# A change to a kernel

A Trainium2 kernel in Tile for eight cores. Each change is traced through the code before it is run; then its result is given, and at the end why.

## The inputs

From the reference program:

~~~python
D_MODEL = 1024
BATCH = 1
SEQ = 1024
DEPTH = 1
CHUNK = 64
Q_BLOCK = 128
DA_HEADS = 8
DA_HEAD_DIM = D_MODEL // (2 * DA_HEADS)
DA_WIDTH = DA_HEADS * 2 * DA_HEAD_DIM
ML_HEADS = 8
ML_WIDTH = D_MODEL
ML_HEAD_DIM = ML_WIDTH // ML_HEADS
CONV_K = 4
N_BUCKETS = 32
MAX_DISTANCE = 128
NORM_EPS = 1e-6
SUBLN_EPS = 1e-5
HEAD_LN_EPS = 1e-5
NEG_INF = -1e30
IN_SIZES = (DA_WIDTH, DA_WIDTH, DA_WIDTH, DA_WIDTH,
            ML_WIDTH, ML_WIDTH, ML_WIDTH, ML_WIDTH, ML_WIDTH,
            ML_HEADS, ML_HEADS, D_MODEL, D_MODEL)
D_IN = 4 * DA_WIDTH + 5 * ML_WIDTH + 2 * ML_HEADS + 2 * D_MODEL
kernel_name = "hybrid_diffattn_mlstm_gated_block"
_drawn_inputs = setup_float32
def setup_float32(seed: int = 0) -> dict:
    key = jax.random.key(0)
    ks = jax.random.split(key, 18)
    b_if = jnp.stack([
        _normal(ks[8], (DEPTH, ML_HEADS), 0.1),
        jnp.linspace(3.0, 6.0, ML_HEADS, dtype=jnp.float32)[None, :] + _normal(ks[9], (DEPTH, ML_HEADS), 0.1),
    ], axis=1)
    return {
        "x": _normal(ks[0], (BATCH, SEQ, D_MODEL), 1.0),
        "norm_w": 1.0 + _normal(ks[1], (DEPTH, D_MODEL), 0.02),
        "w_in": _normal(ks[2], (DEPTH, D_MODEL, D_IN), D_MODEL ** -0.5),
        "lam": _normal(ks[3], (DEPTH, 4, DA_HEAD_DIM), 0.1),
        "subln_w": 1.0 + _normal(ks[4], (DEPTH, 2 * DA_HEAD_DIM), 0.02),
        "rel_bias": _normal(ks[5], (N_BUCKETS, DA_HEADS), 0.1),
        "conv_w": _normal(ks[6], (DEPTH, 2, CONV_K, ML_WIDTH), CONV_K ** -0.5),
        "conv_b": _normal(ks[7], (DEPTH, 2, ML_WIDTH), 0.02),
        "b_if": b_if,
        "mh_w": 1.0 + _normal(ks[10], (DEPTH, ML_WIDTH), 0.02),
        "b_gate": _normal(ks[11], (DEPTH, 2, D_MODEL), 0.02),
        "w_pa": _normal(ks[12], (DEPTH, DA_WIDTH, D_MODEL), DA_WIDTH ** -0.5),
        "w_pm": _normal(ks[13], (DEPTH, ML_WIDTH, D_MODEL), ML_WIDTH ** -0.5),
        "w_out": _normal(ks[14], (DEPTH, D_MODEL, D_MODEL), D_MODEL ** -0.5),
        "norm_final": 1.0 + _normal(ks[15], (D_MODEL,), 0.02),
    }
def setup_float32(seed=0):
    import zlib
    import numpy as np
    out = dict(_drawn_inputs(seed))
    spreads = {}
    factors = {'norm_w': 4.098,
     'lam': 8.0,
     'subln_w': 28.683,
     'rel_bias': 3.353,
     'conv_b': 64.0,
     'mh_w': 37.419,
     'b_gate': 8.0,
     'norm_final': 8.171}
    for name, (base, spread) in spreads.items():
        noise = np.random.default_rng([zlib.crc32(name.encode()), seed]).standard_normal(out[name].shape)
        drawn = base * np.exp(spread * noise) if base else spread * noise
        out[name] = jnp.asarray(drawn.astype(out[name].dtype))
    for name, factor in factors.items():
        out[name] = (out[name] * factor).astype(out[name].dtype)
    return out
def setup_inputs():
    return {k: jnp.asarray(v).astype(jnp.bfloat16) for k, v in setup_float32(0).items()}
~~~

## The kernel

This version passes the check below. Parts that the changes do not touch are left out, as marked.

~~~python
import math
import ml_dtypes
import numpy as np
import concourse.bass as bass
from concourse import mybir
from concourse.kernels.custom_comms.mesh import tile_mesh_allgather_device, tile_mesh_alltoall_device
ALL = ("core_a", "core_b", "hbm")
GROUPS = [list(range(8))]
BF = mybir.dt.bfloat16
F16 = mybir.dt.float16
F32 = mybir.dt.float32
ALU = mybir.AluOpType
# ... lines 13 to 49 left out
def kernel(tc, ins, outs):
# ... lines 51 to 61 left out
    with es:
        cp = es.enter_context(tc.sbuf_pool(name="cp", bufs=1))
        wk = es.enter_context(tc.sbuf_pool(name="wk", bufs=2))
        sm = es.enter_context(tc.sbuf_pool(name="sm", bufs=3))
        dp = es.enter_context(tc.tile_pool(name="dp", bufs=1, space=bass.MemoryType.DRAM))
        pL = es.enter_context(tc.psum_pool(name="pL", bufs=2))
        pP = es.enter_context(tc.psum_pool(name="pP", bufs=2))
        pT = es.enter_context(tc.psum_pool(name="pT", bufs=2))
        es.enter_context(tc.manual_schedule(engines={mybir.EngineType.SP}))
        xr = x[0].rearrange("(b p) d -> p b d", p=128)
        wr = w_in[0].rearrange("(k p) c -> p k c", p=128)
        xb = [cp.tile([128, 4, 1024], BF, name="xb0")]
        xs1 = cp.tile([64, 1024], BF, name="xs1")
        W = {}
        for n in ("daq", "dak", "mlq", "mlk", "daz", "mlo"):
            W[n] = cp.tile([128, 8, 128], BF, name="w_" + n, tag="w_" + n)
        wv = cp.tile([128, 8, 272], BF, name="wv", tag="wv")
        cb = cp.tile([128, 256], BF, name="cb")
        oh_t = cp.tile([32, 384], BF, name="oh_t")
        e16 = cp.tile([128, 128], F16, name="e16")
        cf = cp.tile([128, 512], F32, name="cf")
        ident, J, oh = cb[:, 0:128], cb[:, 128:256], oh_t[:]
        id32, tri32, nmask, pair = cf[:, 0:128], cf[:, 128:256], cf[:, 256:384], cf[:, 384:512]
        ET = mybir.EngineType
        wm = cp.tile([128, 512], BF, name="wm", tag="yos")
# ... lines 87 to 99 left out
        nc.sync.dma_start(out=xb[0][:, 0:1, :], in_=xr[:, 0:1, :])
# ... lines 101 to 104 left out
        nc.sync.dma_start(out=xb[0][:, 1:2, :], in_=xr[:, 1:2, :])
        sv = cp.tile([22, 128], BF, name="sv")
        nc.scalar.dma_start(out=sv[0:8, :], in_=ins["norm_w"][0].rearrange("(k p) -> k p", p=128))
        nc.sync.dma_start(out=xb[0][:, 2:4, :], in_=xr[:, 2:4, :])
# ... lines 109 to 112 left out
        nc.sync.dma_start(out=xs1[:], in_=x[0, bass.ds(512 + pid * 64, 64), :])
        def wload(dst, sec_off):
            nc.sync.dma_start(out=dst, in_=wr[:, :, bass.ds(sec_off + pid * 128, 128)])
        wload(W["daq"][:], 0)
        wload(W["dak"][:], 1024)
        tp = pP.tile([1, 384], F32, tag="proj")
# ... lines 119 to 124 left out
        wload(wv[:, :, 0:128], 2048)
        nc.sync.dma_start(out=td[:], in_=ts[:])
        wload(wv[:, :, 128:256], 6144)
        nc.sync.dma_start(out=wv[:, :, 256:272], in_=wr[:, :, 9216:9232])
# ... lines 129 to 132 left out
        wload(W["daz"][:], 3072)
# ... lines 134 to 138 left out
        wload(W["mlq"][:], 4096)
# ... lines 140 to 144 left out
        wload(W["mlk"][:], 5120)
        wload(W["mlo"][:], 7168)
        W["mlz"] = cp.tile([128, 8, 128], BF, name="w_mlz", tag="w_mlz")
        wload(W["mlz"][:], 8192)
# ... lines 149 to 157 left out
            cs_ = slice(512 * c2, 512 * c2 + 512)
            nc.sync.dma_start(out=nfb[ps_, :], in_=ins["norm_final"][cs_].partition_broadcast(64))
            for h in range(2):
                nc.sync.dma_start(out=xo[ps_, h, :], in_=x[0, bass.ds(h * 512 + pid * 64, 64), cs_])
        svp = pT.tile([128, 22], BF, tag="tr")
        nc.tensor.transpose(svp[:, 0:8], sv[0:8, :], ident[0:8, 0:8])
        svt = cp.tile([128, 8], F32, name="svt")
        nc.vector.tensor_copy(out=svt[:], in_=svp[:, 0:8])
        nwb = svt[:].unsqueeze(2).broadcast_to([128, 8, 128])
        xT = cp.tile([128, 8, 512], F16, name="xT")
        x1m = cp.tile([128, 8, 64], F16, name="x1m")
        x1 = cp.tile([128, 8, 512], F16, name="x1")
        x1v = x1[:].rearrange("p k (R r) -> p k R r", r=64)
        ss = cp.tile([128, 8], F32, name="ss")
        rs = cp.tile([128, 8], F32, name="rs")
        def x_sq(b):
            junk = wk.tile([128, 1024], BF, tag="aT")
            nc.scalar.activation(out=junk[:], in_=xb[0][:, b, :], func=ACT.Square, accum_out=ss[:, b:b + 1])
            nc.gpsimd.tensor_scalar(out=rs[:, b:b + 1], in0=ss[:, b:b + 1], scalar1=1.0 / 1024, scalar2=1e-6, op0=ALU.mult, op1=ALU.add)
            nc.gpsimd.tensor_tensor(out=rs[:, b:b + 1], in0=rs[:, b:b + 1], in1=nh[:, 0:1], op=ALU.pow)
        dgs = cp.tile([128, 5, 128], F16, name="dgs")
        def x_dg(b):
            nc.vector.tensor_scalar(out=dgs[:, b, :], in0=e16[:], scalar1=rs[:, b:b + 1], scalar2=None, op0=ALU.mult)
        def x_tr(b):
            tr = pL.tile([128, 8, 128], F32, tag="L", name="xt%d" % b)
            for k in range(8):
                nc.tensor.matmul(tr[:, k, :], lhsT=xb[0][:, b, k * 128:(k + 1) * 128], rhs=dgs[:, b, :], start=True, stop=True)
            return tr[:]
        def x_out(b, tr):
            nc.vector.tensor_tensor(out=xT[:, :, b * 128:(b + 1) * 128], in0=tr, in1=nwb, op=ALU.mult)
        def x1_sq():
            junk = wk.tile([128, 1024], BF, tag="aT")
            nc.scalar.activation(out=junk[0:64, :], in_=xs1[:], func=ACT.Square, accum_out=ss[0:64, 4:5])
            nc.gpsimd.tensor_scalar(out=rs[0:64, 4:5], in0=ss[0:64, 4:5], scalar1=1.0 / 1024, scalar2=1e-6, op0=ALU.mult, op1=ALU.add)
            nc.gpsimd.tensor_tensor(out=rs[0:64, 4:5], in0=rs[0:64, 4:5], in1=nh[0:64, 0:1], op=ALU.pow)
            nc.vector.tensor_scalar(out=dgs[0:64, 4, 0:64], in0=e16[0:64, 0:64], scalar1=rs[0:64, 4:5], scalar2=None, op0=ALU.mult)
        def x1_tr():
            tr = pT.tile([128, 8, 64], F32, tag="tr", name="xt4")
            for k in range(8):
                nc.tensor.matmul(tr[:, k, :], lhsT=xs1[:, k * 128:(k + 1) * 128], rhs=dgs[0:64, 4, 0:64], start=True, stop=True)
            nc.vector.tensor_tensor(out=x1m[:], in0=tr[:], in1=svt[:].unsqueeze(2).broadcast_to([128, 8, 64]), op=ALU.mult)
        def xcols(k, lo, hi):
            if lo < 512:
                return xT[:, k, lo:hi]
            return x1[:, k, lo - 512:hi - 512]
        PIN = {ET.Pool, ET.DVE, ET.Activation, ET.PE}
        with tc.manual_schedule(engines=PIN):
# ... lines 205 to 221 left out
        def projT(wt, half):
            ps = pP.tile([128, 512], F32, tag="proj")
            for k in range(8):
                nc.tensor.matmul(ps[:], lhsT=wt[:, k, :], rhs=xcols(k, half * 512, half * 512 + 512), start=(k == 0), stop=(k == 7))
            return ps
        HS = [slice(0, 512), slice(512, 1024)]
        qT = cp.tile([128, 1024], F16, name="qT")
        kT = cp.tile([128, 1024], F16, name="kT")
        vda = cp.tile([128, 8, 128], BF, name="vda")
        vml = cp.tile([128, 8, 129], BF, name="vml")
        nc.gpsimd.memset(vml[:, :, 128:129], 1.0)
        ifr = cp.tile([128, 8, 16], F32, name="ifr")
        def proj_qk(hf):
            pq = pP.tile([128, 512], F32, tag="proj", name="pq%d" % hf)
            pk = pP.tile([128, 512], F32, tag="proj", name="pk%d" % hf)
            pcs = (slice(0, 128), slice(128, 256), slice(256, 512)) if hf == 0 else (slice(0, 512),)
            for cs in pcs:
                xs = slice(512 * hf + cs.start, 512 * hf + cs.stop)
                for n, ps in (("daq", pq), ("dak", pk)):
                    for k in range(8):
                        nc.tensor.matmul(ps[:, cs], lhsT=W[n][:, k, :], rhs=xcols(k, xs.start, xs.stop), start=(k == 0), stop=(k == 7))
            nc.scalar.mul(qT[:, HS[hf]], pq[:], 0.125)
            nc.vector.tensor_copy(out=kT[:, HS[hf]], in_=pk[:])
        def proj_q(hf):
            pq = projT(W["daq"], hf)
            nc.scalar.mul(qT[:, HS[hf]], pq[:], 0.125)
        def proj_k(hf):
            pk = projT(W["dak"], hf)
            nc.vector.tensor_copy(out=kT[:, HS[hf]], in_=pk[:])
        def proj_v(hf, lo=0, hi=4):
            for b in range(4 * hf + lo, 4 * hf + hi):
                ps = pP.tile([128, 272], F32, tag="proj")
# ... lines 254 to 261 stand in the diff
            if ps is None:
                ps = projT(W[wname], hf)
            th = wk.tile([128, 512], F32, tag="th")
            nc.scalar.activation(out=th[:], in_=ps[:], func=ACT.Tanh, scale=0.5)
            nc.vector.scalar_tensor_tensor(out=sz[:, HS[hf]], in0=th[:], scalar=1.0, in1=ps[:], op0=ALU.add, op1=ALU.mult)
        with tc.manual_schedule(engines=PIN):
# ... lines 268 to 272 left out
            nc.vector.tensor_reduce(out=ls[:], in_=lp[:], axis=AX.X, op=ALU.add)
# ... lines 274 to 279 left out
        sw_ = cp.tile([128, 22], F32, name="sw_")
        nc.vector.tensor_copy(out=sw_[:], in_=svq[:])
        subw = cp.tile([128, 1], F32, name="subw")
        nc.gpsimd.tensor_scalar(out=subw[:], in0=sw_[:, 8:9], scalar1=0.4, scalar2=0.0, op0=ALU.mult, op1=ALU.add)
        mhw = cp.tile([128, 1], F32, name="mhw")
        nc.gpsimd.tensor_scalar(out=mhw[:], in0=sw_[:, 9:10], scalar1=0.25, scalar2=0.0, op0=ALU.mult, op1=ALU.add)
        hcb = cp.tile([128, 2], F32, name="hcb")
        nc.gpsimd.tensor_scalar(out=hcb[:], in0=sw_[:, 20:22], scalar1=0.5, scalar2=0.0, op0=ALU.mult, op1=ALU.add)
        hbg = cp.tile([128, 2], F32, name="hbg")
        nc.gpsimd.tensor_scalar(out=hbg[:], in0=sw_[:, 10:12], scalar1=0.5, scalar2=0.0, op0=ALU.mult, op1=ALU.add)
        yaT = cp.tile([128, 8, 128], BF, name="yaT")
        ssA = cp.tile([128, 8], F32, name="ssA")
        la = cp.tile([128, 8], F32, name="la")
        yos = {}
        def da_block(i):
# ... lines 295 to 301 left out
            for c0 in range(0, nk, 512):
                cw = min(512, nk - c0)
                for p in range(2):
                    pr = slice(64 * p, 64 * p + 64)
                    nc.tensor.matmul(Ls[p][:, c0:c0 + cw], lhsT=qT[pr, i * 128:(i + 1) * 128], rhs=kT[pr, c0:c0 + cw], start=True, stop=False, skip_group_check=True)
# ... lines 307 to 313 left out
            for p in range(2):
                if i >= 4:
                    nc.vector.tensor_reduce(out=nm[:, p:p + 1], in_=Ls[p][:, 0:nk], axis=AX.X, op=ALU.max, negate=True)
                pt = wk.tile([128, 1024], BF, tag="P%d" % p)
                l1 = sm.tile([128, 1], F32, tag="l1")
                lt = la[:, i:i + 1] if p == 0 else l1[:]
                nc.scalar.activation(out=pt[:, 0:nk], in_=Ls[p][:, 0:nk], func=ACT.Exp, bias=nm[:, p:p + 1], accum_out=lt)
                P.append(pt)
                l.append(lt)
            yield
# ... lines 324 to 326 left out
            at = wk.tile([128, 1024], BF, tag="attn")
            nc.vector.scalar_tensor_tensor(out=at[:, 0:nk], in0=P[1][:, 0:nk], scalar=cc[:, 0:1], in1=P[0][:, 0:nk], op0=ALU.mult, op1=ALU.add)
            yield
# ... lines 330 to 332 left out
            aT = wk.tile([128, 8, 128], BF, tag="aT")
            nc.scalar.copy(out=aT[:, 0:i + 1, :], in_=tr[:, 0:i + 1, :])
            yield
            yo = pT.tile([128, 128], F32, tag="tr")
            for kb in range(i + 1):
                nc.tensor.matmul(yo[:], lhsT=aT[:, kb, :], rhs=vda[:, kb, :], start=(kb == 0), stop=(kb == i))
            jk = wk.tile([128, 128], BF, tag="jk")
            nc.scalar.activation(out=jk[:], in_=yo[:], func=ACT.Square, accum_out=ssA[:, i:i + 1])
            if i % 4 == 0:
                yos[i // 4] = cp.tile([128, 4, 128], F32, name="yos%d" % (i // 4), tag="yos")
            nc.scalar.copy(out=yos[i // 4][:, i % 4, :], in_=yo[:])
        def da_norm(b0, nb):
            bsl, j0 = slice(b0, b0 + nb), b0 % 4
            el = sm.tile([128, 4], F32, tag="el")
            nc.vector.scalar_tensor_tensor(out=el[:, 0:nb], in0=la[:, bsl], scalar=1.28e-3, in1=la[:, bsl], op0=ALU.mult, op1=ALU.mult)
            nc.vector.tensor_tensor(out=el[:, 0:nb], in0=el[:, 0:nb], in1=ssA[:, bsl], op=ALU.add)
            nc.vector.tensor_scalar(out=el[:, 0:nb], in0=el[:, 0:nb], scalar1=1.0 / 128, scalar2=None, op0=ALU.mult)
            nc.gpsimd.tensor_tensor(out=el[:, 0:nb], in0=el[:, 0:nb], in1=nh[:, 0:nb], op=ALU.pow)
            yield
            yt = pT.tile([128, 4, 128], BF, tag="tr")
            for j in range(nb):
                yn = wk.tile([128, 128], BF, tag="yn")
                nc.scalar.activation(out=yn[:], in_=yos[b0 // 4][:, j0 + j, :], func=ACT.Copy, scale=el[:, j:j + 1])
                nc.tensor.transpose(yt[:, j, :], yn[:], ident)
            nc.vector.scalar_tensor_tensor(out=yaT[:, bsl, :], in0=yt[:, 0:nb, :], scalar=subw[:, 0:1], in1=szA[:, b0 * 128:(b0 + nb) * 128].rearrange("p (b t) -> p b t", t=128), op0=ALU.mult, op1=ALU.mult)
        def exchange(src, w, dt, nm):
            dst = cp.tile([128, 8, w], dt, name=nm)
            tile_mesh_alltoall_device(tc, dst[:], src, replica_groups=GROUPS, stream=nm)
            return dst
        yaR, ymR, gR = {}, {}, {}
        G = {}
        def ml_gates():
            ifb = cp.tile([128, 8, 16], F32, name="ifb")
            nc.gpsimd.tensor_tensor(out=ifb[:], in0=ifr[:], in1=bif[:].unsqueeze(1).broadcast_to([128, 8, 16]), op=ALU.add)
            nc.gpsimd.tensor_tensor(out=ifb[:], in0=ifb[:], in1=selt[:].unsqueeze(1).broadcast_to([128, 8, 16]), op=ALU.mult)
            g2 = cp.tile([128, 8, 2], F32, name="g2")
            nc.vector.tensor_reduce(out=g2[:], in_=ifb[:].rearrange("p b (g h) -> p b g h", g=2), axis=AX.X, op=ALU.add)
            ig, fg = g2[:, :, 0], g2[:, :, 1]
            ab = cp.tile([128, 8], F32, name="ab")
# ... lines 372 to 377 stand in the diff
            zz = cp.tile([128, 8], F32, name="zz")
            nc.gpsimd.memset(zz[:], 0.0)
            nc.gpsimd.memset(lfx[:, 0:1], 0.0)
            nc.vector.tensor_tensor_scan(out=lfx[:, 1:8], data0=lf[:, 0:7], data1=zz[:, 0:7], initial=0.0, op0=ALU.add, op1=ALU.add)
            ones32 = cp.tile([128, 128], F32, name="ones32")
            nc.gpsimd.memset(ones32[:], 1.0)
            Bp = pT.tile([128, 8], F32, tag="tr")
            nc.tensor.matmul(Bp[:], lhsT=tri32, rhs=lf[:], start=True, stop=False)
            nc.tensor.matmul(Bp[:], lhsT=ones32[:], rhs=lfx[:], start=False, stop=True)
            Bs = cp.tile([128, 8], F32, name="Bs")
            nc.vector.tensor_copy(out=Bs[:], in_=Bp[:])
            a_ = cp.tile([128, 8], F32, name="a_")
            nc.vector.tensor_tensor(out=a_[:], in0=ig, in1=Bs[:], op=ALU.subtract)
            ah = cp.tile([128, 3, 8], BF, name="ah")
            ar = cp.tile([128, 2, 8], F32, name="ar")
            nc.vector.tensor_copy(out=ah[:, 0, :], in_=a_[:])
            nc.vector.tensor_tensor(out=ar[:, 0, :], in0=a_[:], in1=ah[:, 0, :], op=ALU.subtract)
            nc.vector.tensor_copy(out=ah[:, 1, :], in_=ar[:, 0, :])
            nc.vector.tensor_tensor(out=ar[:, 1, :], in0=ar[:, 0, :], in1=ah[:, 1, :], op=ALU.subtract)
            nc.vector.tensor_copy(out=ah[:, 2, :], in_=ar[:, 1, :])
            G.update(Bs=Bs, a_=a_, ah=ah)
        def ml_gates2():
            Bs, a_, ah = G["Bs"], G["a_"], G["ah"]
            zb = cp.tile([128, 512], BF, name="zb")
            nc.gpsimd.memset(zb[:], 0.0)
            Mbc = cp.tile([128, 1024], F32, name="Mbc")
            for hf in range(2):
                ap_ = pL.tile([128, 4, 128], F32, tag="L", name="ap%d" % hf)
                for b in range(4):
# ... lines 407 to 412 stand in the diff
                nc.tensor.transpose(Mcp[:, b:b + 1], Mr[:, b * 128:(b + 1) * 128], id32[0:1, 0:1])
            emt = cp.tile([128, 8], F32, name="emt")
            nc.vector.tensor_tensor(out=emt[:], in0=Mcp[:], in1=Bs[:], op=ALU.add)
            nc.scalar.activation(out=emt[:], in_=emt[:], func=ACT.Exp, scale=-1.0)
            Mb3 = Mbc[:].rearrange("p (b t) -> p b t", t=128)
            ac = cp.tile([128, 8], F32, name="ac")
            nc.gpsimd.tensor_scalar(out=ac[:], in0=a_[:], scalar1=1.0, scalar2=math.log(0.25 * 128 ** -0.5), op0=ALU.mult, op1=ALU.add)
            wsx = cp.tile([128, 8], F32, name="wsx")
            nc.gpsimd.tensor_tensor(out=wsx[:], in0=ac[:], in1=Mb3[:, :, 127], op=ALU.subtract)
            nc.scalar.activation(out=wsx[:], in_=wsx[:], func=ACT.Exp)
            dec = cp.tile([128, 8], F32, name="dec")
            nc.gpsimd.tensor_tensor(out=dec[:, 1:8], in0=Mb3[:, 0:7, 127], in1=Mb3[:, 1:8, 127], op=ALU.subtract)
            nc.scalar.activation(out=dec[:, 1:8], in_=dec[:, 1:8], func=ACT.Exp)
            Mm = cp.tile([128, 8, 128], F32, name="Mm", tag="Mm")
            for hf in range(2):
                nc.gpsimd.tensor_tensor(out=Mm[:, 4 * hf:4 * hf + 4, :], in0=Mb3[:, 4 * hf:4 * hf + 4, :], in1=nmask.unsqueeze(1).broadcast_to([128, 4, 128]), op=ALU.add)
            G.update(emt=emt, Mb3=Mb3, ac=ac, wsx=wsx, dec=dec, Mm=Mm)
        raws = {n: cp.tile([128, 1027], F16, name="raw" + n) for n in ("mlq", "mlk")}
        sil = {n: cp.tile([128, 1024], BF, name="sil" + n) for n in ("mlq", "mlk")}
        for n in raws:
            nc.gpsimd.memset(raws[n][:, 0:3], 0.0)
        cbr = cp.tile([1, 256], BF, name="cbr")
        for j in range(2):
            nc.sync.dma_start(out=cbr[:, j * 128:(j + 1) * 128], in_=ins["conv_b"][0, j:j + 1, :])
        ones1 = cp.tile([1, 512], BF, name="ones1")
        nc.gpsimd.memset(ones1[:], 1.0)
# ... lines 439 to 479 stand in the diff
        kw = cp.tile([128, 8, 128], BF, name="kw")
        qe = cp.tile([128, 8, 128], BF, name="qe")
        we = cp.tile([128, 8, 128], BF, name="we")
        sw = we
        oz = szM
        Cs = cp.tile([128, 129], F32, name="Cs")
        ymT = cp.tile([128, 8, 128], BF, name="ymT")
        carry = {}
        def ml_front(hf):
            mq, mk = sil["mlq"], sil["mlk"]
            bl = list(range(4 * hf, 4 * hf + 4))
            bsl = slice(4 * hf, 4 * hf + 4)
            Mb3 = G["Mb3"]
            for b in bl:
# ... lines 494 to 499 stand in the diff
            nc.vector.tensor_tensor(out=kw[:, bsl, :], in0=tr[:], in1=G["wsx"][:, bsl].unsqueeze(2).broadcast_to([128, 4, 128]), op=ALU.mult)
            sp = pT.tile([128, 4, 128], F32, tag="tr")
            for j, b in enumerate(bl):
                bs = slice(b * 128, (b + 1) * 128)
                nc.tensor.matmul(sp[:, j, :], lhsT=mk[:, bs], rhs=mq[:, bs], start=True, stop=True)
            nc.vector.tensor_tensor(out=sw[:, bsl, :], in0=sp[:], in1=we[:, bsl, :], op=ALU.mult)
            lo = max(1, 4 * hf)
# ... lines 507 to 514 stand in the diff
        def ml_chunks(hf):
            hs = cp.tile([128, 4, 129], F32, name="hs%d" % hf, tag="hs")
            bst = cp.tile([128, 4, 6], F32, name="bst%d" % hf)
            mv = cp.tile([128, 4, 2], F32, name="mv%d" % hf)
            bsl = slice(4 * hf, 4 * hf + 4)
            for j in range(4):
                b = 4 * hf + j
                pr_, tg = (pT, "tr") if hf == 0 else (pL, "L")
                hp = pr_.tile([128, 129], F32, tag=tg, name="hp%d" % b)
                nc.tensor.matmul(hp[:], lhsT=sw[:, b, :], rhs=vml[:, b, :], start=True, stop=(b == 0))
                if b > 0:
                    nc.tensor.matmul(hp[:], lhsT=qe[:, b, :], rhs=carry["C"][:], start=False, stop=True)
                if b < 7:
                    up = pr_.tile([128, 129], F32, tag=tg, name="up%d" % b)
                    nc.tensor.matmul(up[:], lhsT=kw[:, b, :], rhs=vml[:, b, :], start=True, stop=True)
                    if b == 0:
                        nc.vector.tensor_copy(out=Cs[:], in_=up[:])
                    else:
                        nc.vector.scalar_tensor_tensor(out=Cs[:], in0=Cs[:], scalar=G["dec"][:, b:b + 1], in1=up[:], op0=ALU.mult, op1=ALU.add)
                    Cb = wk.tile([128, 129], BF, tag="Cb")
                    nc.vector.tensor_copy(out=Cb[:], in_=Cs[:])
                    carry["C"] = Cb
                nc.scalar.copy(out=hs[:, j, :], in_=hp[:])
                nc.vector.bn_stats(out=bst[:, j, :], in_=hs[:, j, 0:128])
                nc.vector.bn_aggr(out=mv[:, j, :], in_=bst[:, j, :])
                yield
            d2 = cp.tile([128, 4], F32, name="d2%d" % hf)
            nc.scalar.activation(out=d2[:], in_=hs[:, :, 128], func=ACT.Abs)
            nc.vector.tensor_tensor(out=d2[:], in0=d2[:], in1=G["emt"][:, bsl], op=ALU.max)
            nc.vector.tensor_scalar(out=d2[:], in0=d2[:], scalar1=1e18, scalar2=1e-5 ** 0.5, op0=ALU.min, op1=ALU.mult)
            nc.vector.tensor_tensor(out=d2[:], in0=d2[:], in1=d2[:], op=ALU.mult)
            nc.vector.tensor_tensor(out=d2[:], in0=d2[:], in1=mv[:, :, 1], op=ALU.add)
            nc.gpsimd.tensor_tensor(out=d2[:], in0=d2[:], in1=nh[:, 0:4], op=ALU.pow)
            nmr = cp.tile([128, 4], F32, name="nmr%d" % hf)
            nc.vector.scalar_tensor_tensor(out=nmr[:], in0=mv[:, :, 0], scalar=-1.0, in1=d2[:], op0=ALU.mult, op1=ALU.mult)
            yield
            yt = pr_.tile([128, 4, 128], BF, tag=tg, name="ymt%d" % hf)
            for j in range(4):
                hn = wk.tile([128, 128], BF, tag="yn")
                nc.scalar.activation(out=hn[:], in_=hs[:, j, 0:128], func=ACT.Identity, scale=d2[:, j:j + 1], bias=nmr[:, j:j + 1])
                nc.tensor.transpose(yt[:, j, :], hn[:], ident)
            nc.vector.scalar_tensor_tensor(out=ymT[:, bsl, :], in0=yt[:], scalar=mhw[:, 0:1], in1=oz[:, HS[hf]].rearrange("p (b t) -> p b t", t=128), op0=ALU.mult, op1=ALU.mult)
        def send_y(hf):
            bsl = slice(4 * hf, 4 * hf + 4)
            v = lambda t: t[:, bsl, :].rearrange("p b t -> p (b t)").rearrange("p (s r) -> p s r", r=64)
            return v
        def load_gates():
            for n, o, off in (("ga", "daq", 9232), ("gm", "dak", 10256)):
                W[n] = cp.tile([128, 8, 128], BF, name="w_" + n, tag="w_" + o)
                wload(W[n][:], off)
        def gates(hf):
            gT = cp.tile([128, 8, 128], F16, name="gT%d" % hf, tag="gT")
            for g, n in ((0, "ga"), (1, "gm")):
                ps = pP.tile([128, 512], F32, tag="proj")
                for k in range(8):
                    nc.tensor.matmul(ps[:], lhsT=W[n][:, k, :], rhs=xcols(k, 512 * hf, 512 * hf + 512), start=(k == 0), stop=(k == 7))
                    if k % 2 == 1 and k < 7:
                        yield
                nc.scalar.activation(out=gT[:, :, g * 64:(g + 1) * 64], in_=ps[:].rearrange("p (s r) -> p s r", r=64), func=ACT.Tanh, scale=0.5, bias=hbg[:, g:g + 1])
                if g == 0:
                    yield
            gR[hf] = exchange(gT[:], 128, F16, "gR%d" % hf)
            yield
        TM, MT = {}, {}
        def out_first(hf, g):
            wt, yR = ((wpa, yaR), (wpm, ymR))[g]
            t = wk.tile([128, 8, 64], F32, tag="accmlk")
            TM[hf] = t
            for q in range(2):
                qs = slice(4 * q, 4 * q + 4)
                pp = pP.tile([128, 4, 64], F32, tag="proj", name="pf%d%d" % (hf, q))
                for c in range(4 * q, 4 * q + 4):
                    for k in range(8):
                        nc.tensor.matmul(pp[:, c - 4 * q, :], lhsT=wt[:, k, c * 128:(c + 1) * 128], rhs=yR[hf][:, k, :], start=(k == 0), stop=(k == 7))
                    if c % 4 < 3:
                        yield
                nc.vector.scalar_tensor_tensor(out=t[:, qs, :], in0=gR[hf][:, qs, g * 64:(g + 1) * 64], scalar=1.0, in1=pp[:], op0=ALU.add, op1=ALU.mult)
                yield
        def out_second(hf, g):
            wt, yR = ((wpa, yaR), (wpm, ymR))[g]
            tm = TM[hf]
            ta = wk.tile([128, 8, 64], F32, tag="accmlq")
            mT = wk.tile([128, 8, 64], BF, tag="P0")
            for q in range(2):
                qs = slice(4 * q, 4 * q + 4)
                pp = pL.tile([128, 4, 64], F32, tag="L", name="pa%d%d" % (hf, q))
                for c in range(4 * q, 4 * q + 4):
                    for k in range(8):
                        nc.tensor.matmul(pp[:, c - 4 * q, :], lhsT=wt[:, k, c * 128:(c + 1) * 128], rhs=yR[hf][:, k, :], start=(k == 0), stop=(k == 7))
                    if c % 4 < 3:
                        yield
                nc.vector.scalar_tensor_tensor(out=ta[:, qs, :], in0=gR[hf][:, qs, g * 64:(g + 1) * 64], scalar=1.0, in1=pp[:], op0=ALU.add, op1=ALU.mult)
                nc.vector.tensor_tensor(out=mT[:, qs, :], in0=ta[:, qs, :], in1=tm[:, qs, :], op=ALU.add)
                MT[hf] = mT
                yield
        def out_stage(hf):
            mT = MT[hf]
            po = pP.tile([128, 512], F32, tag="proj", name="po%d" % hf)
            for k in range(8):
                for c2 in range(2):
                    nc.tensor.matmul(po[64 * c2:64 * c2 + 64, :], lhsT=mT[:, k, :], rhs=wo[:, k, HS[c2]], start=(k == 0), stop=(k == 7))
            hres = wk.tile([128, 512], F32, tag="tmq")
            fs = sm.tile([128, 2], F32, tag="fs")
            jf = wk.tile([128, 512], BF, tag="aT")
            QS = [slice(0, 256), slice(256, 512)]
            for q in range(2):
                nc.vector.scalar_tensor_tensor(out=hres[:, QS[q]], in0=po[:, QS[q]], scalar=0.5, in1=xo[:, hf, QS[q]], op0=ALU.mult, op1=ALU.add)
                nc.scalar.activation(out=jf[:, QS[q]], in_=hres[:, QS[q]], func=ACT.Square, accum_out=fs[:, q:q + 1])
            yield
            fp = pT.tile([128, 1], F32, tag="tr")
            for q in range(2):
                nc.tensor.matmul(fp[:], lhsT=pair, rhs=fs[:, q:q + 1], start=(q == 0), stop=(q == 1))
            f2 = sm.tile([128, 1], F32, tag="f2")
            nc.vector.tensor_scalar(out=f2[:], in0=fp[:], scalar1=1.0 / 1024, scalar2=1e-6, op0=ALU.mult, op1=ALU.add)
            nc.gpsimd.tensor_tensor(out=f2[:], in0=f2[:], in1=nh[:, 0:1], op=ALU.pow)
            orow = out[0, HS[hf], :].rearrange("(R r) c -> r R c", r=64)
            for q in range(2):
                ob = wk.tile([128, 256], BF, tag="attn")
                nc.vector.scalar_tensor_tensor(out=ob[:], in0=hres[:, QS[q]], scalar=f2[:, 0:1], in1=nfb[:, QS[q]], op0=ALU.mult, op1=ALU.mult)
                oall = cp.tile([128, 8, 256], BF, name="oall%d%d" % (hf, q), tag=("xb0", "xb1", "wv", "Mm")[2 * hf + q])
                tile_mesh_allgather_device(tc, oall[:], ob[:], "R p f -> S p R f", replica_groups=GROUPS, stream="o%d%d" % (hf, q))
                for c2 in range(2):
                    co = 512 * c2 + 256 * q
                    (nc.sync if hf == 0 or c2 == 0 else nc.scalar).dma_start(out=orow[:, :, co:co + 256], in_=oall[64 * c2:64 * c2 + 64, :, :])
# ... lines 639 to 645 stand in the diff
        with tc.manual_schedule(engines=PIN):
            step(0)
            proj_v(0, 0, 1)
            step(1)
            proj_v(0, 1, 2)
            step(0)
            proj_v(0, 2, 3)
            step(0, 1, 2)
            proj_v(0, 3, 4)
            step(1, 2, 0)
            pz = projT(W["daz"], 0)
            step(2, 1)
            thz = wk.tile([128, 512], F32, tag="th")
            nc.scalar.activation(out=thz[:], in_=pz[:], func=ACT.Tanh, scale=0.5)
            step(3)
            nc.vector.scalar_tensor_tensor(out=szA[:, HS[0]], in0=thz[:], scalar=1.0, in1=pz[:], op0=ALU.add, op1=ALU.mult)
            proj_q(1)
# ... lines 663 to 696 stand in the diff
        o0, m1 = out_stage(0), out_first(1, 1)
        next(o0)
        with tc.manual_schedule(engines={ET.PE, ET.DVE}):
            for _ in range(5):
                next(m1)
            run(o0)
            run(m1)
            run(out_second(1, 0))
            run(out_stage(1))
~~~

## The check

Each version is built for the chip and then run in the instruction-level simulator with its race detector on. The run must end, and the outputs must be finite and agree with the reference within bounds. A version can fail by a data race, a semaphore race, a deadlock, NaN or inf, wrong values, a read of memory that it has not written, or a refusal by the build. The simulator fills memory that was never written with NaN and refuses most reads of bytes that still belong to an earlier tile. Tile gives a tile its slot at its first write; tiles of one tag take their slots in the order in which the code first writes them, while other ready work may be reordered; a deadlock over slots is found when the kernel is built.

## Change 1, to the kernel above

~~~diff
--- before.py
+++ after.py
@@ -254,8 +254,9 @@
                 for k in range(8):
                     nc.tensor.matmul(ps[:], lhsT=xcols(k, b * 128, b * 128 + 128), rhs=wv[:, k, :], start=(k == 0), stop=(k == 7))
                 nc.vector.tensor_copy(out=ifr[:, b, :], in_=ps[:, 256:272])
-                nc.scalar.copy(out=vda[:, b, :], in_=ps[:, 0:128])
-                nc.scalar.copy(out=vml[:, b, 0:128], in_=ps[:, 128:256])
+                cpy = nc.scalar.copy if hf == 0 else nc.vector.tensor_copy
+                cpy(out=vda[:, b, :], in_=ps[:, 0:128])
+                cpy(out=vml[:, b, 0:128], in_=ps[:, 128:256])
         szA = cp.tile([128, 1024], BF, name="szA")
         szM = cp.tile([128, 1024], BF, name="szM")
         def silu_part(sz, wname, hf, ps=None):
@@ -372,6 +373,7 @@
             nc.scalar.activation(out=ab[:], in_=fg, func=ACT.Abs)
             nc.scalar.activation(out=ab[:], in_=ab[:], func=ACT.Exp, scale=-1.0)
             nc.scalar.activation(out=ab[:], in_=ab[:], func=ACT.Ln, bias=1.0)
+            yield
             lf = cp.tile([128, 8], F32, name="lf")
             nc.vector.scalar_tensor_tensor(out=lf[:], in0=fg, scalar=0.0, in1=ab[:], op0=ALU.min, op1=ALU.subtract)
             lfx = cp.tile([128, 8], F32, name="lfx")
@@ -407,6 +409,7 @@
                     for j in range(3):
                         nc.tensor.matmul(ap_[:, b, :], lhsT=ah[:, j, 4 * hf + b:4 * hf + b + 1].broadcast_to([128, 128]), rhs=ident, start=(j == 0), stop=(j == 2))
                 nc.vector.tensor_tensor_scan(out=Mbc[:, HS[hf]], data0=ap_[:].rearrange("p b t -> p (b t)"), data1=zb[:], initial=(0.0 if hf == 0 else Mbc[:, 511:512]), op0=ALU.max, op1=ALU.max)
+            yield
             Mr = Mbc[0:1, :]
             Mcp = pT.tile([128, 8], F32, tag="tr")
             for b in range(8):
@@ -439,41 +442,16 @@
         cdg = cp.tile([128, 8, 128], F16, name="cdg")
         for j in range(8):
             nc.gpsimd.tensor_scalar(out=cdg[:, j, :], in0=e16[:], scalar1=sw_[:, 12 + j:13 + j], scalar2=0.0, op0=ALU.mult, op1=ALU.add)
-        def conv_silu(n, base, hf, eng):
+        def conv_silu(n, hf):
             raw = raws[n]
+            t = 0 if n == "mlq" else 1
             ps = projT(W[n], hf)
             (nc.vector.tensor_copy if hf == 0 else nc.scalar.copy)(out=raw[:, 3 + hf * 512:3 + hf * 512 + 512], in_=ps[:])
-            t = 0 if n == "mlq" else 1
-            rw = [raw[:, j + hf * 512:j + hf * 512 + 512] for j in range(4)]
-            tap = [sw_[:, base + j:base + j + 1] for j in range(4)]
-            cbias = sw_[:, 20 + t:21 + t]
-            if eng == "pe":
-                acc = pP.tile([128, 512], F32, tag="proj")
-                if hf == 1:
-                    nc.tensor.matmul(acc[:], lhsT=cbr[:, t * 128:(t + 1) * 128], rhs=ones1[:], start=True, stop=False)
-                for j in range(4):
-                    nc.tensor.matmul(acc[:], lhsT=cdg[:, 4 * t + j, :], rhs=rw[j], start=(hf == 0 and j == 0), stop=(j == 3))
-                th = wk.tile([128, 512], F32, tag="th")
-                if hf == 1:
-                    nc.scalar.activation(out=th[:], in_=acc[:], func=ACT.Tanh, scale=0.5)
-                    nc.vector.scalar_tensor_tensor(out=sil[n][:, HS[hf]], in0=th[:], scalar=1.0, in1=acc[:], op0=ALU.add, op1=ALU.mult)
-                    return
-                nc.scalar.activation(out=th[:], in_=acc[:], func=ACT.Tanh, scale=0.5, bias=hcb[:, t:t + 1])
-                nc.gpsimd.tensor_scalar(out=th[:], in0=th[:], scalar1=1.0, scalar2=1.0, op0=ALU.mult, op1=ALU.add)
-                nc.vector.scalar_tensor_tensor(out=sil[n][:, HS[hf]], in0=acc[:], scalar=cbias, in1=th[:], op0=ALU.add, op1=ALU.mult)
-                return
-            elif eng == "dve":
-                acc = wk.tile([128, 512], F32, tag="accmlq")
-                nc.vector.tensor_scalar(out=acc[:], in0=rw[3], scalar1=tap[3], scalar2=cbias, op0=ALU.mult, op1=ALU.add)
-                for j in range(3):
-                    nc.vector.scalar_tensor_tensor(out=acc[:], in0=rw[j], scalar=tap[j], in1=acc[:], op0=ALU.mult, op1=ALU.add)
-            else:
-                acc = wk.tile([128, 512], F32, tag="accmlk")
-                nc.gpsimd.tensor_scalar(out=acc[:], in0=rw[3], scalar1=tap[3], scalar2=cbias, op0=ALU.mult, op1=ALU.add)
-                for j in range(3):
-                    tt = wk.tile([128, 512], F32, tag="tmq")
-                    nc.gpsimd.tensor_scalar(out=tt[:], in0=rw[j], scalar1=tap[j], scalar2=0.0, op0=ALU.mult, op1=ALU.add)
-                    nc.gpsimd.tensor_tensor(out=acc[:], in0=acc[:], in1=tt[:], op=ALU.add)
+            yield
+            acc = pP.tile([128, 512], F32, tag="proj")
+            nc.tensor.matmul(acc[:], lhsT=cbr[:, t * 128:(t + 1) * 128], rhs=ones1[:], start=True, stop=False)
+            for j in range(4):
+                nc.tensor.matmul(acc[:], lhsT=cdg[:, 4 * t + j, :], rhs=raw[:, j + hf * 512:j + hf * 512 + 512], start=False, stop=(j == 3))
             th = wk.tile([128, 512], F32, tag="th")
             nc.scalar.activation(out=th[:], in_=acc[:], func=ACT.Tanh, scale=0.5)
             nc.vector.scalar_tensor_tensor(out=sil[n][:, HS[hf]], in0=th[:], scalar=1.0, in1=acc[:], op0=ALU.add, op1=ALU.mult)
@@ -494,6 +472,7 @@
                 if b:
                     nc.scalar.activation(out=qe[:, b, :], in_=Mb3[:, b, :], func=ACT.Exp, scale=-1.0, bias=Mb3[:, b - 1, 127:128])
                 nc.scalar.activation(out=we[:, b, :], in_=G["Mm"][:, b, :], func=ACT.Exp, scale=-1.0, bias=G["ac"][:, b:b + 1])
+            yield
             tr = pT.tile([128, 4, 128], BF, tag="tr")
             for j, b in enumerate(bl):
                 nc.tensor.transpose(tr[:, j, :], mk[:, b * 128:(b + 1) * 128], ident)
@@ -507,8 +486,9 @@
             nc.vector.tensor_tensor(out=qe[:, lo:4 * hf + 4, :], in0=qe[:, lo:4 * hf + 4, :], in1=mq[:, lo * 128:(4 * hf + 4) * 128].rearrange("p (b t) -> p b t", t=128), op=ALU.mult)
         def ml_oz(hf):
             ps = projT(W["mlo"], hf)
-            th = wk.tile([128, 512], F32, tag="th")
+            th = wk.tile([128, 512], F32, tag="tmq")
             nc.scalar.activation(out=th[:], in_=ps[:], func=ACT.Tanh, scale=0.5)
+            yield
             silu_part(szM, "mlz", hf)
             nc.gpsimd.tensor_scalar(out=th[:], in0=th[:], scalar1=1.0, scalar2=1.0, op0=ALU.mult, op1=ALU.add)
             nc.gpsimd.tensor_tensor(out=oz[:, HS[hf]], in0=th[:], in1=szM[:, HS[hf]], op=ALU.mult)
@@ -639,7 +619,7 @@
         def run(g):
             for _ in g:
                 pass
-        d = [da_block(i) for i in range(4)]
+        d = [da_block(i) for i in range(8)]
         def step(*bs):
             for b in bs:
                 next(d[b], None)
@@ -663,34 +643,88 @@
             step(2, 3)
             proj_k(1)
             step(3)
+            step(4)
             proj_v(1, 0, 1)
             step(3)
-            proj_v(1, 1, 4)
-        run(da_block(4))
-        conv_silu("mlk", 16, 0, "pe")
-        conv_silu("mlq", 12, 0, "pe")
-        ml_gates()
-        run(da_norm(0, 4))
+            proj_v(1, 1, 3)
+            step(4)
+            proj_v(1, 3, 4)
+            step(4)
+            gA, gB = ml_gates(), ml_gates2()
+            next(gA)
+            ck, cq = conv_silu("mlk", 0), conv_silu("mlq", 0)
+            next(ck)
+            step(4)
+            next(cq)
+            run(gA)
+            step(5)
+            run(ck)
+            n0 = da_norm(0, 4)
+            next(n0)
+            run(cq)
+            oz0 = ml_oz(0)
+            next(oz0)
+            step(5)
+            run(n0)
         yaR[0] = exchange(send_y(0)(yaT), 64, BF, "yaR0")
-        ml_gates2()
-        run(da_block(5))
-        ml_front(0)
-        ml_oz(0)
-        run(ml_chunks(0))
+        load_gates()
+        with tc.manual_schedule(engines=PIN):
+            run(oz0)
+            next(gB)
+            step(5)
+            ck, cq = conv_silu("mlk", 1), conv_silu("mlq", 1)
+            next(ck)
+            step(5)
+            run(gB)
+            step(6)
+            f0 = ml_front(0)
+            next(f0)
+            next(cq)
+            run(f0)
+            step(6)
+            c0 = ml_chunks(0)
+            next(c0)
+            run(ck)
+            next(c0)
+            step(6)
+            run(cq)
+            next(c0)
+            step(6)
+            pz = projT(W["daz"], 1)
+            next(c0)
+            step(7)
+            silu_part(szA, None, 1, pz)
+            next(c0)
+            oz1 = ml_oz(1)
+            next(oz1)
+            run(c0)
         ymR[0] = exchange(send_y(0)(ymT), 64, BF, "ymR0")
-        load_gates()
-        conv_silu("mlk", 16, 1, "pe")
-        conv_silu("mlq", 12, 1, "pe")
-        run(da_block(6))
-        ml_front(1)
-        silu_part(szA, "daz", 1)
-        run(da_block(7))
-        ml_oz(1)
-        run(ml_chunks(1))
+        with tc.manual_schedule(engines=PIN):
+            step(7)
+            f1 = ml_front(1)
+            next(f1)
+            run(oz1)
+            run(f1)
+            step(7)
+            g0 = gates(0)
+            c1 = ml_chunks(1)
+            next(c1)
+            next(g0)
+            next(c1)
+            step(7)
+            next(g0)
+            next(c1)
+            next(g0)
+            next(c1)
+            n1 = da_norm(4, 4)
+            next(n1)
+            next(g0)
+            next(c1)
+            run(n1)
+        yaR[1] = exchange(send_y(1)(yaT), 64, BF, "yaR1")
+        run(c1)
         ymR[1] = exchange(send_y(1)(ymT), 64, BF, "ymR1")
-        run(da_norm(4, 4))
-        yaR[1] = exchange(send_y(1)(yaT), 64, BF, "yaR1")
-        run(gates(0))
+        run(g0)
         run(gates(1))
         run(out_first(0, 0))
         run(out_second(0, 1))
~~~

### Trace

1. The diff, hunk by hunk.
 - `proj_v`: the copies into `vda` and `vml` go to VectorE when `hf == 1`; PSUM tag `proj`.
 - `ml_gates`, `ml_gates2`, `ml_front`: one `yield` each; they become generators or gain a pause.
 - `conv_silu`: only the TensorE form remains, with the bias matmul for both halves, and a `yield` after the `raw` copy.
 - `ml_oz`: its `th` moves from tag `th` to tag `tmq`, plus a `yield`.
 - `d` holds 8 `da_block` generators instead of 4.
 - Driver: blocks 4 to 7, conv, gates, norm, front and chunks are interleaved. The first part is appended to the existing `with tc.manual_schedule(engines=PIN)` body, and two new PIN bodies follow. `load_gates` moves up.

2. `proj_v`. VectorE may read fp32 PSUM and write bf16 SBUF. The target slices `vda[:, b, :]` and `vml[:, b, 0:128]` keep their shapes, and column 128 of `vml` still comes from the memset. Legal.

3. Steps per `da_block`. The printed yields are three: after the Exp loop, after `at`, after the `aT` copy. Could the omitted lines hold another? In the old driver block 0 gets `step(0)`, `step(0)`, `step(0, 1, 2)`, `step(1, 2, 0)`: four. Block 3 gets `step(3)`, `step(2, 3)`, `step(3)`, `step(3)`: four. The old `da_norm(0, 4)` needs all four blocks finished, so four `next` calls finish a block and three yields is the count. The fourth segment is `yo`, `jk`, and the copy into `yos`.

4. Step counts in the new driver. Block 4: after `step(3)`; after `proj_v(1, 1, 3)`; after `proj_v(1, 3, 4)`; after `next(ck)`: four. Block 5: after `run(gA)`, after `next(oz0)`, after `next(gB)`, after the second `next(ck)`: four. Block 6 has four, and block 7 four (after `pz`, after the `ymR[0]` exchange, after `run(f1)`, after the second `next(c1)`). No block is left unfinished before its norm. Block 4's fourth segment reads `vda` 0 to 4, and `proj_v(1, 0, 1)` has written block 4 by then.

5. Producers of moved reads. `next(gB)` takes `G["Bs"]`, `G["a_"]`, `G["ah"]`, all set at the end of `run(gA)`. `next(f0)` reads `G["Mm"]` and `G["ac"]`, set by `run(gB)` just before. `f0`'s transposes read `sil["mlk"]` half 0, written in `run(ck)`, and `mq` comes from `run(cq)`. `f1` follows the half-1 `run(ck)` and `run(cq)`. `c0`'s last part reads `oz` half 0, from `run(oz0)`; `n1` reads `szA` half 1, from `silu_part(szA, None, 1, pz)`. Every name has a writer ahead of it.

6. Convolution. For `hf == 0` the taps read `raw` columns 0..514: 0..2 zeroed, 3..514 copied before the `yield`. For `hf == 1` they read 512..1026, where 512..514 come from half 0. The bias is now the opening matmul with `start=True` and the taps add onto it: one group in one bank. The value equals the old `acc + cbias`.

7. Tags `tmq` and `hs`. `tmq` has two `wk` slots: `oz0`'s and `oz1`'s `th`, then `hres`. `oz0` ends before `oz1` begins, so no wait turns backwards. `hs1` is first written at `next(c1)`, after `run(c0)` has issued all reads of `hs0`; with `cp` at one slot that order matters and it holds here.

8. Tag `yos`, also in `cp` with `bufs=1`. The line is `yos[i // 4] = cp.tile([128, 4, 128], F32, name="yos%d" % (i // 4), tag="yos")` under `if i % 4 == 0`. Block 0 makes `yos0` and block 4 makes `yos1`, both in one slot. The first write of `yos1` is `nc.scalar.copy(out=yos[i // 4][:, i % 4, :], in_=yo[:])` in block 4's fourth segment. Are all reads of `yos0` issued before it?

9. The reads of `yos0` are in `da_norm(0, 4)`: `nc.scalar.activation(out=yn[:], in_=yos[b0 // 4][:, j0 + j, :], ...)`, after its `yield`, for j = 0..3. The order written is: `next(ck)`, `step(4)` (the fourth), `next(cq)`, `run(gA)`, `step(5)`, `run(ck)`, `n0 = da_norm(0, 4)`, `next(n0)`, `run(cq)`, `next(oz0)`, `step(5)`, `run(n0)`. So the ScalarE copy into `yos1` stands before all four ScalarE reads of `yos0`.

10. The old driver also had `run(da_block(4))` before `run(da_norm(0, 4))`. What made that work? Both calls stood at the outer indentation, where only `engines={mybir.EngineType.SP}` is under a manual schedule. ScalarE was then free: the copy could wait for the slot while the ready `da_norm` activations went ahead of it. In the new code both sit at the deeper indentation, inside `with tc.manual_schedule(engines=PIN)`, and `PIN` contains `ET.Activation`. ScalarE keeps the written order there, and the Trainium skill's PSUM page gives ScalarE's queue as strict FIFO.

11. The cycle is then closed. The copy into `yos1` needs the only `yos` slot, which is released once every access of `yos0` is done. The last accesses are `n0`'s activations, behind that copy on the same pinned engine. No second slot exists, no `bufs` argument is passed on the tile, and `wm`, the tag's earlier user, precedes both. The dict entry `yos[0]` survives, so `n0` really does name the old tile.

12. Remaining places. `yos1` is finished well before `da_norm(4, 4)`, with no third tile. `load_gates` reuses the `w_daq` and `w_dak` slots after `proj_q(1)` and `proj_k(1)`, their last readers. `carry["C"]` passes from chunk 3 in `c0` to `c1` in order. The `pz` tile is consumed before more than one other `proj` tile is requested.

13. Weighing. One fault was found: the single `yos` slot is asked for by block 4 ahead of its release, on an engine whose order is now fixed. It does not depend on timing and would be met when the kernel is scheduled, before any simulation. The remaining uncertainty is whether `manual_schedule` holds ScalarE strictly to written order. The forecast is a slot deadlock reported by the build.

Verdict before the run: it deadlocks (chance of passing: 5 in 100).

### Result

The version deadlocked.

~~~text
concourse.bass_interp.DeadlockException: Deadlock detected!
Tile yos1_739 (needed by I-740, InstTensorCopy from kernel.py::344) is waiting for a slot of tag 'yos' of pool 'cp' (bufs=1); all of that tag's slots are held by yos0_544.
Tile ps_816 (needed by I-817, InstMatmult from kernel.py::225) is waiting for a slot of tag 'proj' of pool 'pP' (bufs=2); all of that tag's slots are held by acc_793, acc_807.
If the tiles on a line above must be live at the same time, raise bufs= for their tag or give some of them another tag.
Core 0, ins I-788, InstActivation from kernel.py::321 deadlocked waiting for instruction I-740, InstTensorCopy from kernel.py::344 to start in instruction I-788
Core 0, ins I-792, InstActivation from kernel.py::321 deadlocked waiting for instruction I-788, InstActivation from kernel.py::321 to start in instruction I-792
Core 0, ins I-800, InstActivation from kernel.py::456 deadlocked waiting for instruction I-792, InstActivation from kernel.py::321 to start in instruction I-800
Core 0, ins I-801, InstTensorScalarPtr from kernel.py::457 deadlocked waiting for instruction I-800, InstActivation from kernel.py::456 to complete in instruction I-801
Core 0, ins I-803, InstTensorScalarPtr from kernel.py::348 deadlocked waiting for instruction I-801, InstTensorScalarPtr from kernel.py::457 to start in instruction I-803
Core 0, ins I-804, InstTensorTensor from kernel.py::349 deadlocked waiting for instruction I-803, InstTensorScalarPtr from kernel.py::348 to complete in instruction I-804
Core 0, ins I-805, InstTensorScalarPtr from kernel.py::350 deadlocked waiting for instruction I-804, InstTensorTensor from kernel.py::349 to complete in instruction I-805
Core 0, ins I-806, InstTensorTensor from kernel.py::351 deadlocked waiting for instruction I-805, InstTensorScalarPtr from kernel.py::350 to complete in instruction I-806
[cut]
~~~

## Trying a fix

Steps 9 to 11 found it: I-740, the copy at line 344, needs the one `yos` slot while yos0_544 awaits the reads of `run(n0)` behind it on ScalarE. The `proj` wait follows from that. The repair puts block 4's last step behind `run(n0)`, needing no memory.

~~~diff
--- before.py
+++ after.py
@@ -655,5 +655,4 @@
             ck, cq = conv_silu("mlk", 0), conv_silu("mlq", 0)
             next(ck)
-            step(4)
             next(cq)
             run(gA)
@@ -667,4 +666,5 @@
             step(5)
             run(n0)
+            step(4)
         yaR[0] = exchange(send_y(0)(yaT), 64, BF, "yaR0")
         load_gates()
~~~

All four ScalarE reads of `yos0` now precede the first write of `yos1`, so the slot frees without a turn back. Block 4 still gets four steps. Its `aT` lives longer, but block 5 writes its own only after `next(gB)`, and the tag has two slots. `yo` takes a `tr` slot after the norm's tile. The remaining risk is a second fault in the later interleaving or in left-out lines, which the first deadlock hid. Chance of passing: 85 in 100.

The patched version passed the check.

The pass confirms that the order over the one `yos` slot was the fault and that no second one stood behind it in this check; the patched version was not run on a chip. The patch cures the fault. It gives up the place of block 4's last step between the two conv starts, where the change had put it. The other place to mend is `yos1`'s slot, as the message hints.

## Why change 1 failed

A tile that shares a single slot can be written only after every access of the tile before it is done. Where that first write stands on a pinned engine, the accesses on the same engine inside the same `manual_schedule` body therefore have to be written ahead of it. So does everything on that engine inside that body that the accesses on other engines wait for. The rule comes from `bufs=1` on `cp`, the shared tag `yos`, and `ET.Activation` in `PIN`.

Before the change block 4's last part and the norm stood in the same order, but only SP was pinned there, so ready ScalarE reads of the norm could go ahead of the waiting copy.

On a chip. The build stops while the instructions are being ordered, so no program exists and nothing reaches a chip.

The trace in hindsight. The forecast was right, by the right cause. Steps 8 to 11 decided it, and they hold.

Step 3 could not read the omitted lines of `da_block` and took three yields from the printed ones and the old driver's calls. The patched version keeps four steps for block 4 and passes, which agrees. Step 11 rests partly on omitted lines for the use of `wm`. Step 10's FIFO rule speaks of the chip's queue; the order in the build comes from `manual_schedule`.

The result settles step 13's doubt whether `manual_schedule` holds ScalarE to the written order: an Exp with no use for the `yos` slot is reported as waiting for the copy to start.

To carry over. When work is moved into a schedule that pins an engine, find for each tag the new tile's first write and the old tile whose slot it needs; with one slot that is the tile before. If the write stands on the pinned engine, the old tile's accesses on that engine inside the same schedule, and whatever there its accesses on other engines depend on, must be written before it.
